# A change to a kernel

A Trainium2 kernel in Tile for eight cores. Each change is traced through the code before it is run; then its result is given, and at the end why.

## The inputs

From the reference program:

~~~python
D_MODEL = 2048
BATCH = 1
SEQ = 256
DEPTH = 2
N_MIXERS = 2
PLE_DIM = 256
CONV_K = 31
FFN_CONV_K = 3
D_FF = 5632
DIFF_HEAD_DIM = 128
DIFF_HEADS = D_MODEL // (2 * DIFF_HEAD_DIM)
Q_BLOCK = 128
N_CONV_LAYERS = (DEPTH + 1) // 2
N_ATTN_LAYERS = DEPTH // 2
RMS_EPS = 1e-6
LN_EPS = 1e-5
MASK_VALUE = -1e30
kernel_name = "hybrid_conformer_conv_diff_attn_convffn"
_drawn_inputs = setup_float32
def setup_float32(seed: int = 0) -> dict:
    key = jax.random.key(0)
    ks = jax.random.split(key, 32)
    D, F, dh = D_MODEL, D_FF, DIFF_HEAD_DIM
    na, nb = N_CONV_LAYERS, N_ATTN_LAYERS
    nrm = lambda k, shape, s: jax.random.normal(k, shape, jnp.float32) * s
    gain = lambda k, shape: 1.0 + 0.05 * jax.random.normal(k, shape, jnp.float32)
    return {
        "x": nrm(ks[0], (BATCH, SEQ, D), 1.0),
        "p": nrm(ks[1], (DEPTH, BATCH, SEQ, PLE_DIM), 1.0),
        "pre_mix_g": gain(ks[2], (DEPTH, D)),
        "post_mix_g": gain(ks[3], (DEPTH, D)),
        "conv_w_pw1": nrm(ks[4], (na, D, 2 * D), D ** -0.5),
        "conv_b_pw1": nrm(ks[5], (na, 2 * D), 0.02),
        "conv_w_dw": nrm(ks[6], (na, CONV_K, D), CONV_K ** -0.5),
        "conv_b_dw": nrm(ks[7], (na, D), 0.02),
        "conv_ln_g": gain(ks[8], (na, D)),
        "conv_ln_b": nrm(ks[9], (na, D), 0.02),
        "conv_w_pw2": nrm(ks[10], (na, D, D), D ** -0.5),
        "conv_b_pw2": nrm(ks[11], (na, D), 0.02),
        "attn_w_qkv": nrm(ks[12], (nb, D, 3 * D), D ** -0.5),
        "attn_lambda_q1": nrm(ks[13], (nb, dh), 0.1),
        "attn_lambda_k1": nrm(ks[14], (nb, dh), 0.1),
        "attn_lambda_q2": nrm(ks[15], (nb, dh), 0.1),
        "attn_lambda_k2": nrm(ks[16], (nb, dh), 0.1),
        "attn_subln_g": gain(ks[17], (nb, 2 * dh)),
        "attn_w_o": nrm(ks[18], (nb, D, D), D ** -0.5),
        "pre_ffn_g": gain(ks[19], (DEPTH, D)),
        "post_ffn_g": gain(ks[20], (DEPTH, D)),
        "ffn_w_in": nrm(ks[21], (DEPTH, D, 2 * F), D ** -0.5),
        "ffn_w_dw": nrm(ks[22], (DEPTH, FFN_CONV_K, 2 * F), FFN_CONV_K ** -0.5),
        "ffn_w_out": nrm(ks[23], (DEPTH, F, D), F ** -0.5),
        "ple_pre_g": gain(ks[24], (DEPTH, D)),
        "ple_w_gate": nrm(ks[25], (DEPTH, D, D), D ** -0.5),
        "ple_b_gate": nrm(ks[26], (DEPTH, D), 0.02),
        "ple_w_proj": nrm(ks[27], (DEPTH, PLE_DIM, D), PLE_DIM ** -0.5),
        "ple_post_g": gain(ks[28], (DEPTH, D)),
    }
def setup_float32(seed=0):
    import zlib
    import numpy as np
    out = dict(_drawn_inputs(seed))
    spreads = {}
    factors = {'attn_lambda_q1': 64.0,
     'attn_lambda_k1': 54.752,
     'attn_subln_g': 2.691,
     'ple_pre_g': 4.48,
     'ple_b_gate': 24.143,
     'attn_lambda_q2': 6.281,
     'attn_lambda_k2': 6.853}
    for name, (base, spread) in spreads.items():
        noise = np.random.default_rng([zlib.crc32(name.encode()), seed]).standard_normal(out[name].shape)
        drawn = base * np.exp(spread * noise) if base else spread * noise
        out[name] = __import__('jax').numpy.asarray(drawn.astype(out[name].dtype))
    for name, factor in factors.items():
        out[name] = (out[name] * factor).astype(out[name].dtype)
    return out
def setup_inputs():
    return {k: jnp.asarray(v).astype(jnp.bfloat16) for k, v in setup_float32(0).items()}
~~~

## The kernel

This version passes the check below. Parts that the changes do not touch are left out, as marked.

~~~python
import math
from concourse import mybir
import concourse.bass as bass
G = [list(range(8))]
X8 = ("core_a", "core_b", "hbm")
AF = mybir.ActivationFunctionType
OP = mybir.AluOpType
AX = mybir.AxisListType
BF = mybir.dt.bfloat16
FP = mybir.dt.float32
EPS = 1e-6
LN_EPS = 1e-5
KC = 16
LAMBDA_INIT = 0.8 - 0.6 * math.exp(-0.3 * 1)
def input_shard_spec():
    return {
        "conv_w_dw": (None, None, X8),
        "conv_b_dw": (None, X8),
        "conv_ln_g": (None, X8),
        "conv_ln_b": (None, X8),
        "conv_w_pw2": (None, X8, None),
        "attn_w_o": (None, X8, None),
# ... lines 23 to 27 left out
def kernel(tc, ins, outs):
    nc = tc.nc
    pid_s = nc.sync.partition_id()
    out_d = outs[0]
    from contextlib import ExitStack
    with ExitStack() as es:
        const = es.enter_context(tc.sbuf_pool(name="const", bufs=1))
        w8 = es.enter_context(tc.sbuf_pool(name="w8", bufs=16))
        gat = es.enter_context(tc.sbuf_pool(name="gat", bufs=2))
        wk = es.enter_context(tc.sbuf_pool(name="wk", bufs=2))
# ... lines 38 to 42 left out
        ident = const.tile([128, 128], BF, name="ident")
# ... lines 44 to 46 left out
        onesD = const.tile([128, 128], BF, name="onesD")
        nc.vector.memset(onesD[:], 1.0 / 2048)
        epsc = const.tile([128, 2], FP, name="epsc")
        nc.vector.memset(epsc[:, 0:1], EPS)
        nc.vector.memset(epsc[:, 1:2], LN_EPS)
        def unit(name, shape=None):
            return w8.tile([128] + (shape or [4096]), BF, tag="w8", name=name)
# ... lines 54 to 56 left out
        prow = init1[:, 2048:3072].rearrange("p (a b) -> p a b", a=4)
        lamrow = init1[:, 3072:3584].rearrange("p (a b) -> p a b", a=4)
        dwrow = init2[0:31, 0:256]
        fdrow = init2[0:6, 256:1664]
# ... lines 61 to 63 left out
        garow = [const.tile([96, 128], BF, name=f"garow{i}") for i in range(2)]
        gnames = ["pre_mix_g", "post_mix_g", "pre_ffn_g", "post_ffn_g", "ple_pre_g", "ple_post_g"]
        def load_gain(i):
            nc.scalar.dma_start(out=garow[i // 3][(i % 3) * 32:(i % 3) * 32 + 32, :],
                                in_=ins[gnames[i]].rearrange("l (c p) -> (l c) p", p=128))
        load_gain(0)
        nc.scalar.dma_start(out=dwrow, in_=ins["conv_w_dw"][0])
        lrow = const.tile([16, 128], BF, name="lrow")
        b2row = const.tile([16, 128], BF, name="b2row")
        r2 = lambda ap: ap.rearrange("l (j p) -> (l j) p", p=128)
        hist = []
        def wload(out, in_, pace=True):
            i = nc.sync.dma_start(out=out, in_=in_)
            if not pace:
                return
            if len(hist) >= 2:
                tc.add_manual_dep(i.ins, hist[-2].ins.name,
                                  mybir.DependencyInfo(mybir.DependencyClass.Sync, mybir.DependencyReason.DATA),
                                  reason="pace weight loads")
            hist.append(i)
        def cols(name, l, off, width, stepper, parts=2):
            t = unit(f"{name}{l}_{off}", [KC, width])
            src = ins[name][l].rearrange("(k p) f -> p k f", p=128)
            kp = KC // parts
            for u in range(parts):
                sl = src[:, u * kp:(u + 1) * kp, :]
                sl = sl[:, :, bass.ds(pid_s * stepper + off, width)] if stepper else sl[:, :, off:off + width]
                wload(t[:, u * kp:(u + 1) * kp, :], sl)
            return t
        def rows(name, l, starts):
            ts = []
            for i, st in enumerate(starts):
                if i % 2 == 0:
                    t = unit(f"{name}{l}_{st}", [2, 2048])
                wload(t[:, i % 2, :], ins[name][l, st:st + 128, :])
                ts.append(t[:, i % 2, :])
            return ts
        def load_win(l):
            ts = [cols("ffn_w_in", l, o, 256, 704) for o in (0, 5632, 256, 5632 + 256)]
            t = unit(f"win{l}_4", [KC, 256])
            src = ins["ffn_w_in"][l].rearrange("(k p) f -> p k f", p=128)
            for u in range(2):
                for d, so, n in ((0, 512, 192), (192, 5632 + 640, 64)):
                    wload(t[:, 8 * u:8 * u + 8, d:d + n], src[:, 8 * u:8 * u + 8, bass.ds(pid_s * 704 + so, n)])
            ts.append(t)
            ts.append(cols("ffn_w_in", l, 5632 + 512, 128, 704))
            return ts
        WOUT = [0, 128, 256, 384, 512, 576]
        pw1_src = ins["conv_w_pw1"][0].rearrange("(k p) f -> p k f", p=128)
        pw1 = [unit(f"pw1_{h}", [KC, 256]) for h in range(2)]
        for u in range(4):
            for h in range(2):
                wload(pw1[h][:, 4 * u:4 * u + 4, :],
                      pw1_src[:, 4 * u:4 * u + 4, bass.ds(pid_s * 256 + h * 2048, 256)])
        bp = ins["conv_b_pw1"]
        for h in range(2):
            nc.sync.dma_start(out=lrow[2 * h:2 * h + 2, :], in_=r2(bp[:, bass.ds(pid_s * 256 + h * 2048, 256)]))
        fdv = ins["ffn_w_dw"].rearrange("l k f -> (l k) f")
        for d, so, n in ((0, 0, 704), (704, 5632 + 640, 64), (768, 5632, 640)):
            nc.sync.dma_start(out=fdrow[:, d:d + n], in_=fdv[:, bass.ds(pid_s * 704 + so, n)])
        wproj = const.tile([128, 2, 2, 256], BF, name="wproj")
        for l in range(2):
            wload(wproj[:, l, :, :], ins["ple_w_proj"][l].rearrange("(k p) f -> p k f", p=128))
        pw2 = rows("conv_w_pw2", 0, [0, 128])
        mask = const.tile([128, 256], FP, name="mask")
# ... lines 129 to 131 left out
        ones256 = const.tile([128, 128], BF, name="ones256")
        nc.vector.memset(ones256[:], 1.0 / 256)
        onesF = const.tile([128, 16], FP, name="onesF")
        nc.vector.memset(onesF[:], 1.0)
        onesLN = const.tile([128, 128], FP, name="onesLN")
        nc.vector.memset(onesLN[:], 1.0 / (2048 * 16))
        msum = const.tile([128, 16], BF, name="msum")
        with nc.allow_low_precision(reason="0/1 selector"):
            nc.vector.tensor_reduce(out=msum[:], in_=ident[:].rearrange("p (r t) -> p t r", t=16), axis=AX.X, op=OP.add)
        def size(ap):
            n = 1
            for d in ap.shape[1:]:
                n *= d
            return n
        def A(out, in_, func, psum=False, **kw):
            ptr = sum(1 for k in ("bias", "scale") if k in kw and not isinstance(kw[k], (int, float)))
            return ("A", (size(out) + (61 if psum else 112)) / 1.2 + 93 * ptr,
                    lambda: nc.scalar.activation(out, in_, func, **kw))
        def V(name, *args, n=None, ptr=0, fast=False, **kw):
            n = size(args[0]) if n is None else n
            return ("V", (n / (2 if fast else 1) + 66) / 0.96 + 60 * ptr, lambda: getattr(nc.vector, name)(*args, **kw))
        def P(mms):
            cost = sum(max(27.0, size(m[2]) * 0.53) * (4 if m[2].dtype == FP else 1) for m in mms)
            def emit():
                for o, l, r, st, sp in mms:
                    nc.tensor.matmul(o, l, r, start=st, stop=sp)
            return ("P", cost, emit)
        def X(dst, src, nbytes, lag=0, **pat):
            def emit():
                with tc.collective(replica_groups=G, shared_outs=[dst], sems=1) as cc:
                    inc = cc.remote_dma_broadcast_einops(dst, src, remote_sem=cc.sems[0], **pat)
                    cc.wait_inc(cc.sems[0], inc, acquire=[dst])
            return ("X", nbytes / 360.0, emit, lag)
        SEM = 150.0
        clock = {"A": 0.0, "V": 0.0, "P": 0.0, "X": 0.0, "G": 0.0}
        events, free = {}, {"mm": [0.0, 0.0], "ch": [0.0, 0.0], "acc0": [0.0], "acc1": [0.0], "acc2": [0.0], "acc3": [0.0]}
        WEIGHTS_UNTIL, WEIGHT_QUEUE = 72000.0, 1500.0
        def run(gens):
            live = []
            seq = [0]
            def add(g, prio, ready):
                seq[0] += 1
                st = {"g": g, "prio": prio, "ready": ready, "ops": [], "end": ready, "id": seq[0], "wait": None}
                live.append(st)
                step(st)
            def step(st):
                while True:
                    try:
# ... lines 180 to 196 left out
                    elif k == "done":
                        events[it[1]] = st["ready"]
                    elif k in ("wait", "acq"):
                        st["wait"] = it
                        if not unblock(st):
# ... lines 202 to 248 left out
        gv = const.tile([128, 6, 2, KC], FP, name="gv")
        G_PREMIX, G_POSTMIX, G_PREFFN, G_POSTFFN, G_PLEPRE, G_PLEPOST = range(6)
        hst = [const.tile([128, KC, 16], FP, name=f"hst{i}") for i in range(2)]
        hT = [None, None]
        dwc = const.tile([128, 2, 31], FP, name="dwc")
# ... lines 254 to 256 left out
        lv = const.tile([128, 32], FP, name="lv")
        BA, BG, BDW, LNG, LNB, BGATE, SUBG, B2 = 0, 2, 4, 6, 8, 10, 14, 16
        lvh = const.tile([128, 16], FP, name="lvh")
        fdc = const.tile([128, 11, 6], FP, name="fdc")
        projh = const.tile([128, 2, 2, 256], BF, name="projh")
        lam2 = const.tile([128, 2], FP, name="lam2")
        lame = const.tile([128, 2], FP, name="lame")
        lams = const.tile([128, 4], FP, name="lams")
        lt = const.tile([128, 3], FP, name="lt")
        u_g = const.tile([128, 2, 30 + 256], BF, name="u_g")
        nc.vector.memset(u_g[:, :, 0:30], 0.0)
        z = const.tile([128, 11, 2 + 256], BF, name="z")
        nc.vector.memset(z[:, :, 0:2], 0.0)
        act = [const.tile([128, 6, 128], BF, name=f"act{i}") for i in range(2)]
        for hf in range(2):
            nc.vector.memset(act[hf][0:64, 5, :], 0.0)
        qT = const.tile([128, 2, 256], BF, name="qT")
        kT = const.tile([128, 2, 256], BF, name="kT")
        vt = const.tile([128, 2, 256], BF, name="vt")
        win = [load_win(0), None]
# ... lines 277 to 282 left out
        win[1] = load_win(1)
        wout[1] = rows("ffn_w_out", 1, WOUT)
        wgate[1] = cols("ple_w_gate", 1, 0, 256, 0)
        def bc_t(ap):
            return ap[:, None, :].to_broadcast([128, KC, 16])
        def bc_c(ap):
            return ap[:, :, None].to_broadcast([128, KC, 16])
        def chtile(name):
            return ps_ch.tile([128, 512], FP, tag="ch", name=name)
        def mmtile(name):
            return ps_mm.tile([128, 4, 128], FP, tag="mm", name=name)
        def recip1p(e):
            yield V("tensor_scalar_min", e, e, 1e18, fast=True)
            yield A(e, e, AF.Ln, bias=1.0)
            yield A(e, e, AF.Exp, scale=-1.0)
        def sig_mul(out, e, x):
            yield from recip1p(e)
            yield V("tensor_mul", out, x, e)
        def rstd_of(sq):
            yield ("acq", "ch")
            st = chtile("st")
            yield P([(st[:, 0:16], onesD[:], sq[:, c, :], c == 0, c == KC - 1) for c in range(KC)])
            r = sm.tile([128, 16], FP, tag="rstd", bufs=4, name="r")
            yield A(r[:], st[:, 0:16], AF.Ln, psum=True, bias=epsc[:, 0:1])
            yield ("rel", "ch")
            yield A(r[:], r[:], AF.Exp, scale=-0.5)
            return r
        def prenorm_gather(hf, gi, l):
            h = hst[hf]
            hg = sm.tile([128, KC, 16], FP, tag="hg", name="hg")
            sq = sm.tile([128, KC, 16], BF, tag="sq", name="sq")
            yield [A(sq[:], h[:], AF.Square), V("tensor_mul", hg[:], h[:], bc_c(gv[:, gi, l, :]))]
            r = yield from rstd_of(sq)
            hn = sm.tile([128, KC, 16], BF, tag="hn", name="hn")
            yield V("tensor_mul", hn[:], hg[:], bc_t(r[:]))
            g = gat.tile([128, 8, KC, 16], BF, tag=f"g{hf}", name=f"g{hf}", bufs=1)
            yield X(g[:], hn[:], 2048 * 256, repeat="R p c t -> S p R c t")
            hT[hf] = g
        def postnorm(hf, y, gi, l, psum=True):
            h = hst[hf]
            yg = sm.tile([128, KC, 16], FP, tag="yg", bufs=3, name="yg")
            sq = sm.tile([128, KC, 16], BF, tag="sq", name="sq")
            yield [A(sq[:], y, AF.Square, psum=psum), V("tensor_mul", yg[:], y, bc_c(gv[:, gi, l, :]))]
            if psum:
                yield ("rel", "ch")
            r = yield from rstd_of(sq)
            yield V("tensor_mul", yg[:], yg[:], bc_t(r[:]))
            yield V("tensor_add", h[:], h[:], yg[:])
        def evac(src, psb, n, key):
            o, i = src[:, n * 512:(n + 1) * 512], psb[n][:]
            yield V("tensor_copy", o, i) if n % 2 else A(o, i, AF.Copy, psum=True)
            yield ("rel", f"acc{n}")
            yield ("done", key + (n,))
        def row_parallel(key, hf, lhs, w, early=0, ready=None):
            src = wk.tile([128, 2048], BF, tag="a2a_s", name="a2a_s")
            psb = [None] * 4
            nk = len(lhs)
            def mms(n, ks):
                return P([(psb[n][:], lhs[k], w[k][:, n * 512:(n + 1) * 512], k == 0, k == nk - 1) for k in ks])
            for n in range(4):
                if early:
                    yield ("acq", f"acc{n}")
                    psb[n] = ps_acc.tile([128, 512], FP, tag=f"acc{n}", bufs=1, name=f"acc{n}")
                    yield mms(n, range(early))
            if ready:
                yield ("wait", ready)
            yield ("prio", 0.0 + 0.1 * hf)
            for n in range(4):
                if not early:
                    yield ("acq", f"acc{n}")
                    psb[n] = ps_acc.tile([128, 512], FP, tag=f"acc{n}", bufs=1, name=f"acc{n}")
                yield mms(n, range(early, nk))
                yield ("spawn", evac(src, psb, n, key), None)
                yield ("lag", -SEM)
            for n in range(4):
                yield ("wait", key + (n,))
            rx = wk.tile([128, 2048], BF, tag="a2a_r", name="a2a_r")
            yield X(rx[:], src[:], 4096 * 128, rearrange="R (S a) f -> S (R a) f", sizes={"S": 8, "R": 8, "a": 16})
            yield ("acq", "ch")
            yp = chtile("yp")
            y = yp[:, 0:256].rearrange("p (c t) -> p c t", t=16)
            yield P([(y[:, c, :], rx[:, c * 128:(c + 1) * 128], msum[:], True, True) for c in range(KC)])
            return y
        def stage0(hf):
# ... lines 367 to 377 left out
            yield V("tensor_copy", hst[hf][:].rearrange("p c t -> p (c t)"), yp[:, 0:256])
            yield ("rel", "ch")
            yield from prenorm_gather(hf, G_PREMIX, 0)
        def adma(out, in_):
            return ("A", 400.0, lambda: nc.scalar.dma_start(out=out, in_=in_))
        def gdma(out, in_):
            return ("G", 500.0, lambda: nc.gpsimd.dma_start(out=out, in_=in_))
        def prep_dw():
            yield ("lag", 5200)
            yield ("acq", "ch")
            pt = chtile("pt")
            yield P([(pt[:, j * 31:(j + 1) * 31], dwrow[:, j * 128:(j + 1) * 128], ident[0:31, 0:31], True, True) for j in range(2)])
            yield V("tensor_copy", dwc[:].rearrange("p a b -> p (a b)"), pt[:, 0:62])
            yield ("rel", "ch")
            for j in range(2):
                for a, b in ((0, 16), (16, 31)):
                    yield ("G", 2200.0, lambda: nc.gpsimd.affine_select(
                        out=diag[j][:, a:b, :], in_=dwc[:, j, a:b, None].to_broadcast([128, b - a, 128]),
                        compare_op=OP.is_equal, fill=0.0, base=0, pattern=[[0, b - a], [-1, 128]], channel_multiplier=1))
        def prep_vec():
            nc.gpsimd.dma_start(out=lrow[4:6, :], in_=r2(ins["conv_b_dw"]))
            nc.gpsimd.dma_start(out=lrow[6:8, :], in_=r2(ins["conv_ln_g"]))
            nc.gpsimd.dma_start(out=lrow[8:10, :], in_=r2(ins["conv_ln_b"]))
            nc.gpsimd.dma_start(out=lrow[10:14, :], in_=r2(ins["ple_b_gate"]))
            nc.gpsimd.dma_start(out=lrow[14:16, :], in_=r2(ins["attn_subln_g"]))
            yield ("lag", 9500)
            yield adma(b2row[:], ins["conv_b_pw2"].rearrange("l (c p) -> (l c) p", p=128))
            yield ("lag", 2500)
            yield ("acq", "ch")
            pt = chtile("pt")
            yield P([(pt[:, 0:16], lrow[:], ident[0:16, 0:16], True, True), (pt[:, 16:32], b2row[:], ident[0:16, 0:16], True, True)])
# ... lines 409 to 412 left out
            for i in range(1, 6):
                yield ("A", 400.0, lambda: load_gain(i))
            yield adma(prow, ins["p"].rearrange("l b (h t) d -> t (l b h) d", t=128))
            for i, n in enumerate(["attn_lambda_q1", "attn_lambda_k1", "attn_lambda_q2", "attn_lambda_k2"]):
                yield adma(lamrow[:, i, :], ins[n][0].partition_broadcast(128))
            yield ("lag", 4000)
            yield ("acq", "ch")
            pt = chtile("pt")
            yield P([(pt[:, 96 * i:96 * i + 96], garow[i][:], ident[0:96, 0:96], True, True) for i in range(2)])
# ... lines 422 to 429 left out
            for l in range(2):
                yield ("acq", "ch")
                pt = chtile("pt")
                yield P([(pt[:, k * 256 + h * 128:k * 256 + (h + 1) * 128], prow[:, l * 2 + h, k * 128:(k + 1) * 128], ident[:], True, True)
                         for h in range(2) for k in range(2)])
                pT = wk.tile([128, 2, 256], BF, tag="sg", bufs=4, name="pT")
                yield V("tensor_copy", pT[:].rearrange("p a b -> p (a b)"), pt[:])
                yield ("rel", "ch")
                yield ("acq", "ch")
                pt = chtile("pt")
                yield P([(pt[:, j * 256:(j + 1) * 256], wproj[:, l, k, j * 128:(j + 1) * 128], pT[:, k, :], k == 0, k == 1)
                         for j in range(2) for k in range(2)])
                yield A(projh[:, l, :, :].rearrange("p a b -> p (a b)"), pt[:], AF.Copy, psum=True)
                yield ("rel", "ch")
            ltmp = wk.tile([128, 2, 128], FP, tag="sg", bufs=4, name="ltmp")
            yield V("tensor_mul", ltmp[:], lamrow[:, 0::2, :], lamrow[:, 1::2, :])
            yield V("tensor_reduce", n=256, out=lam2[:], in_=ltmp[:], axis=AX.X, op=OP.add)
            yield A(lame[:], lam2[:], AF.Exp)
# ... lines 448 to 455 left out
        def hk(g, k):
            return g[:, :, k, :]
        def glu(hf, j, ps):
            th = wk.tile([128, 128], FP, tag="th", bufs=4, name="th")
            a2 = wk.tile([128, 128], FP, tag="th", bufs=4, name="a2")
            yield A(th[:], ps[2 + j], AF.Exp, psum=True, bias=lvh[:, BG + j:BG + j + 1], scale=-1.0)
            yield A(a2[:], ps[j], AF.Identity, psum=True, bias=lv[:, BA + j:BA + j + 1])
            yield ("done", ("gluev", hf, j))
            yield from sig_mul(u_g[:, j, 30 + hf * 128:30 + (hf + 1) * 128], th[:], a2[:])
            yield ("done", ("glu", hf, j))
        def pw1_glu(hf):
            def mms(c4, ks):
                return P([(ps[c4], pw1[c4 // 2][:, k, (c4 % 2) * 128:(c4 % 2 + 1) * 128], hk(hT[hf], k), k == 0, k == KC - 1) for k in ks])
            if hf == 0:
                for n in range(4):
                    yield ("acq", f"acc{n}")
                psb = [ps_acc.tile([128, 512], FP, tag=f"acc{n}", bufs=1, name=f"pw1a{n}") for n in range(4)]
                ps = [b[:, 0:128] for b in psb]
                for q in range(4):
                    for c4 in (2, 0, 3, 1):
                        yield mms(c4, range(4 * q, 4 * q + 4))
            else:
                yield ("acq", "mm")
                psb = mmtile("pw1ps")
                ps = [psb[:, n, :] for n in range(4)]
                for c4 in (2, 0, 3, 1):
                    for q in range(2):
                        yield mms(c4, range(8 * q, 8 * q + 8))
            for j in range(2):
                yield ("spawn", glu(hf, j, ps), 0.5 + 0.1 * hf)
            for j in range(2):
                yield ("wait", ("gluev", hf, j))
            if hf == 0:
                for n in range(4):
                    yield ("rel", f"acc{n}")
            else:
                yield ("rel", "mm")
        def conv31(hf):
            u = wk.tile([128, 2, 2, 128], FP, tag="facc", bufs=3, name="uc")
            yield ("acq", "mm")
            ps = mmtile("cvps")
            for j in range(2):
                yield ("wait", ("glu", hf, j))
                yield ("wait", ("glu", 0, j))
                for a, b in ((0, 8), (8, 16), (16, 24), (24, 31)):
                    yield P([(ps[:, j, :], diag[j][:, t, :], u_g[:, j, hf * 128 + t:hf * 128 + t + 128], t == 0, t == 30) for t in range(a, b)])
            for j in range(2):
                yield A(u[:, 0, j, :], ps[:, j, :], AF.Identity, psum=True, bias=lv[:, BDW + j:BDW + j + 1])
            yield ("rel", "mm")
            yield ("prio", 0.0 + 0.1 * hf)
            yield V("tensor_mul", u[:, 1, :, :], u[:, 0, :, :], u[:, 0, :, :])
            yield ("acq", "ch")
            st = chtile("lnst")
            yield P([(st[0:16, 0:256], onesF[:], u[:, :, j, :], j == 0, j == 1) for j in range(2)])
            ss = wk.tile([16, 256], FP, tag="lnx", bufs=3, name="ss")
            yield V("tensor_copy", ss[:], st[0:16, 0:256])
            yield ("rel", "ch")
            sr = wk.tile([128, 256], FP, tag="lnx", bufs=3, name="sr")
            yield X(sr[:], ss[:], 1024 * 128, repeat="R p f -> S (R p) f")
            yield ("acq", "ch")
            st = chtile("lnt")
            yield P([(st[:, 0:256], onesLN[:], sr[:], True, True)])
            m = wk.tile([128, 3, 128], FP, tag="lnm", name="lnm")
            yield V("tensor_copy", m[:, 0, :], st[:, 0:128])
            yield V("tensor_mul", m[:, 1, :], m[:, 0, :], m[:, 0, :])
            yield V("tensor_sub", m[:, 2, :], st[:, 128:256], m[:, 1, :])
            yield ("rel", "ch")
            yield V("tensor_scalar_max", m[:, 2, :], m[:, 2, :], 0.0, fast=True)
            yield A(m[:, 2, :], m[:, 2, :], AF.Ln, bias=epsc[:, 1:2])
            v = wk.tile([128, 2, 128], FP, tag="sg", bufs=4, name="lnv")
            yield [A(m[:, 2, :], m[:, 2, :], AF.Exp, scale=-0.5),
                   V("tensor_sub", v[:], u[:, 0, :, :], m[:, 0:1, :].to_broadcast([128, 2, 128]))]
            yield V("tensor_mul", v[:], v[:], m[:, 2:3, :].to_broadcast([128, 2, 128]))
            s = wk.tile([128, 2, 128], BF, tag="h5", bufs=8, name="lns")
            yield [A(v[:, j, :], v[:, j, :], AF.Identity, bias=lv[:, LNB + j:LNB + j + 1], scale=lv[:, LNG + j:LNG + j + 1]) for j in range(2)]
            e = wk.tile([128, 2, 128], FP, tag="sg", bufs=4, name="lne")
            yield A(e[:], v[:], AF.Exp, scale=-1.0)
            yield from sig_mul(s[:], e[:], v[:])
            y = yield from row_parallel(("pw2", hf), hf, [s[:, j, :] for j in range(2)], pw2)
            yb = sm.tile([128, KC, 16], FP, tag="yg", bufs=3, name="yb")
            yield V("tensor_add", yb[:], y, bc_c(lv[:, B2:B2 + 16]))
            yield ("rel", "ch")
            yield from postnorm(hf, yb[:], G_POSTMIX, 0, psum=False)
        GROUPS = [[0, 5, 1, 6], [2, 7, 3, 8], [4, 9, 10]]
        def ffn_group(l, hf, gi, ps, key):
# ... lines 541 to 548 left out
            acc = wk.tile([128, 4, 128], FP, tag="facc", bufs=3, name="facc")
            for i, ct in enumerate(grp):
                yield A(acc[:, i, :], ps[:, i, :], AF.Copy, psum=True, scale=fdc[:, ct, l * 3 + 2:l * 3 + 3])
                yield ("lag", -SEM)
            yield ("rel", "mm")
            for t in range(2):
                for i, ct in enumerate(grp):
                    yield V("scalar_tensor_tensor", acc[:, i, :], z[:, zo + i, o + t:o + t + 128], fdc[:, ct, l * 3 + t:l * 3 + t + 1], acc[:, i, :],
                            OP.mult, OP.add, ptr=1)
                    yield ("lag", -SEM)
            yield ("lag", SEM)
            sg = wk.tile([128, 2, 128], FP, tag="sg", bufs=4, name="sg")
            if gi < 2:
                yield [A(sg[:], acc[:, 0::2, :], AF.Exp, scale=-1.0),
                       V("tensor_mul", acc[:, 1::2, :], acc[:, 0::2, :], acc[:, 1::2, :])]
                yield from sig_mul(act[hf][:, 2 * gi:2 * gi + 2, :], sg[:], acc[:, 1::2, :])
            else:
                sh = wk.tile([128, 128], FP, tag="th", bufs=4, name="sh")
                yield [A(sg[:, 0, :], acc[:, 0, :], AF.Exp, scale=-1.0), A(sg[64:128, 1, :], acc[0:64, 2, :], AF.Exp, scale=-1.0),
                       A(sh[64:128, :], acc[0:64, 2, :], AF.Copy),
                       V("tensor_mul", acc[:, 1, :], acc[:, 0, :], acc[:, 1, :])]
                yield V("tensor_mul", sh[64:128, :], sh[64:128, :], acc[64:128, 2, :])
# ... lines 571 to 575 left out
                yield A(sg[64:128, 1, :], sg[64:128, 1, :], AF.Exp, scale=-1.0)
                yield V("tensor_mul", act[hf][:, 4, :], acc[:, 1, :], sg[:, 0, :])
                yield V("tensor_mul", act[hf][64:128, 5, :], sh[64:128, :], sg[64:128, 1, :])
            yield ("done", key + (gi,))
        def ffn(l, hf):
            key = ("ffn", l, hf)
            yield ("prio", 3.0 + 0.1 * hf)
            for gi, grp in enumerate(GROUPS):
                yield ("acq", "mm")
                ps = mmtile("wips")
                for i, ct in enumerate(grp):
                    for q in range(2):
                        mms = []
                        for k in range(8 * q, 8 * q + 8):
                            if ct == 10:
                                lhs = win[l][4][:, k, 128:256]
                            else:
                                j = ct % 5
                                lhs = win[l][2 * (j // 2) + ct // 5][:, k, (j % 2) * 128:(j % 2 + 1) * 128]
                            mms.append((ps[:, i, :], lhs, hk(hT[hf], k), k == 0, k == KC - 1))
                        yield P(mms)
                        yield ("lag", -SEM)
                yield ("spawn", ffn_group(l, hf, gi, ps, key), 2.0 + 0.1 * hf)
            yield ("done", key)
            yield ("wait", key + (1,))
            return (yield from row_parallel(key + ("out",), hf, [act[hf][:, k, :] for k in range(6)], wout[l], early=4, ready=key + (2,)))
        def ple_gate(l, hf, j, ps, src, key):
            th = wk.tile([128, 128], FP, tag="th", bufs=4, name="th")
            yield A(th[:], ps[:, j, :], AF.Exp, psum=True, bias=lvh[:, BGATE + 2 * l + j:BGATE + 2 * l + j + 1], scale=-1.0)
            yield from recip1p(th[:])
            yield V("tensor_mul", src[:, :, j, :], projh[:, l, j, hf * 128:(hf + 1) * 128].rearrange("p (s t) -> p s t", t=16),
                    th[:].rearrange("p (s t) -> p s t", t=16))
            yield ("done", key + (j,))
        def ple(l, hf):
            key = ("ple", l, hf)
            yield ("prio", 0.2 + 0.1 * hf)
            yield ("acq", "mm")
            ps = mmtile("plps")
            src = wk.tile([128, 8, 2, 16], BF, tag="h5", bufs=8, name="pl_s")
            for j in range(2):
                yield P([(ps[:, j, :], wgate[l][:, k, j * 128:(j + 1) * 128], hk(hT[hf], k), k == 0, k == KC - 1) for k in range(KC)])
                yield ("spawn", ple_gate(l, hf, j, ps, src, key), None)
                yield ("lag", -SEM)
            for j in range(2):
                yield ("wait", key + (j,))
            yield ("rel", "mm")
            rx = wk.tile([128, 8, 32], BF, tag="h5", bufs=8, name="pl_r")
            yield X(rx[:], src[:].rearrange("p s j t -> p s (j t)"), 512 * 128, rearrange="R p S f -> S p R f")
            y = rx[:].rearrange("p r (j t) -> p (r j) t", t=16)
            yield from postnorm(hf, y, G_PLEPOST, l, psum=False)
        scale = 128 ** -0.5
        def vpath(hf, pv):
            pvv = pv[:].rearrange("p a b -> p (a b)")
            vT = wk.tile([128, 2, 128], BF, tag="h5", bufs=8, name="vT")
            yield A(vT[:], pv[:, 0:2, :], AF.Copy, psum=True)
            yield ("rel", "mm")
            yield ("acq", "ch")
            pt = chtile("vtps")
            yield P([(pt[:, j * 128:(j + 1) * 128], vT[:, j, :], ident[:], True, True) for j in range(2)])
            yield V("tensor_copy", vt[:, hf, :], pt[:, 0:256])
            yield ("rel", "ch")
            yield ("done", ("v", hf))
        def qkcopy(hf, ps):
            sl = slice(hf * 128, (hf + 1) * 128)
            yield [V("tensor_copy", qT[:, :, sl], ps[:, 0:2, :]), A(kT[:, :, sl], ps[:, 2:4, :], AF.Copy, psum=True)]
            yield ("rel", "mm")
            yield ("done", ("qk", hf))
        def softmax(hf):
# ... lines 644 to 649 left out
            ps = ps_mm.tile([128, 2, 256], FP, tag="mm", name="scps")
            yield P([(ps[:, c, 0:kw], qT[:, c, hf * 128:(hf + 1) * 128], kT[:, c, 0:kw], True, True) for c in range(2)])
            s = wk.tile([128, 2, 256], FP, tag="facc", bufs=3, name="s")
            yield V("tensor_add", s[:, :, 0:kw], ps[:, :, 0:kw], mask[:, None, 256 - kw:256].to_broadcast([128, 2, kw]))
            yield ("rel", "mm")
            mx = wk.tile([128, 2], FP, tag="mx", name="mx")
            yield V("tensor_reduce", n=2 * kw, out=mx[:], in_=s[:, :, 0:kw], axis=AX.X, op=OP.max)
            yield V("tensor_scalar_mul", mx[:], mx[:], -scale)
            sm_ = wk.tile([128, 2], FP, tag="smx", name="smx")
            yield [A(s[:, c, 0:kw], s[:, c, 0:kw], AF.Exp, bias=mx[:, c:c + 1], scale=scale, accum_out=sm_[:, c:c + 1]) for c in range(2)]
            rc = wk.tile([128, 2], FP, tag="rc", name="rc")
# ... lines 661 to 663 left out
            wt = wk.tile([128, 256], BF, tag="h5", bufs=8, name="wt")
            yield V("scalar_tensor_tensor", wt[:, 0:kw], s[:, 0, 0:kw], rc[:, 0:1], s[:, 1, 0:kw], OP.mult, OP.add, ptr=1)
            yield ("acq", "ch")
            tp = chtile("tps")
            yield P([(tp[:, b * 128:(b + 1) * 128], wt[:, b * 128:(b + 1) * 128], ident[:], True, True) for b in range(nk)])
            wT = wk.tile([128, 2, 128], BF, tag="h5", bufs=8, name="wT")
# ... lines 670 to 674 left out
        def attention(hf):
# ... lines 676 to 702 left out
            sq = wk.tile([128, 2, 128], BF, tag="h5", bufs=8, name="osq")
            og = wk.tile([128, 2, 128], FP, tag="sg", bufs=4, name="og")
# ... lines 705 to 710 left out
            r = wk.tile([128, 1, 128], FP, tag="th", bufs=4, name="orstd")
            yield A(r[:, 0, :], st[:, 0:128], AF.Ln, psum=True, bias=lams[:, 3:4])
            yield ("rel", "ch")
            yield A(r[:, 0, :], r[:, 0, :], AF.Exp, scale=-0.5)
            oT = wk.tile([128, 2, 128], BF, tag="h5", bufs=8, name="oT")
            yield V("tensor_mul", oT[:], og[:], r[:].to_broadcast([128, 2, 128]))
            return (yield from row_parallel(("wo", hf), hf, [oT[:, j, :] for j in range(2)], wo))
        def final_evac(ob, ps, n, key):
            o, i = ob[:, n * 512:(n + 1) * 512], ps[0:16, :]
            yield V("tensor_copy", o, i) if n % 2 else A(o, i, AF.Copy, psum=True)
            yield ("rel", f"acc{n}")
            yield ("done", key + (n,))
        def final(hf):
            ho = sm.tile([128, KC, 16], BF, tag="hn", name="ho")
            yield V("tensor_copy", ho[:], hst[hf][:], fast=True)
            ob = wk.tile([16, 2048], BF, tag="a2a_s", name="ob")
            key = ("fin", hf)
            for n in range(4):
                yield ("acq", f"acc{n}")
                ps = ps_acc.tile([128, 512], FP, tag=f"acc{n}", bufs=1, name="fin")
# ... lines 731 to 735 left out
            rx = wk.tile([128, 2048], BF, tag="a2a_r", name="a2a_f")
# ... lines 737 to 760 left out
        E_ = mybir.EngineType
# ... lines 762 to 764 left out
~~~

## The check

Each version is built for the chip and then run in the instruction-level simulator with its race detector on. The run must end, and the outputs must be finite and agree with the reference within bounds. A version can fail by a data race, a semaphore race, a deadlock, NaN or inf, wrong values, a read of memory that it has not written, or a refusal by the build. The simulator fills memory that was never written with NaN and refuses most reads of bytes that still belong to an earlier tile. Tile gives a tile its slot at its first write; tiles of one tag take their slots in the order in which the code first writes them, while other ready work may be reordered; a deadlock over slots is found when the kernel is built.

## Change 1, to the kernel above

~~~diff
--- before.py
+++ after.py
@@ -64,7 +64,7 @@
         garow = [const.tile([96, 128], BF, name=f"garow{i}") for i in range(2)]
         gnames = ["pre_mix_g", "post_mix_g", "pre_ffn_g", "post_ffn_g", "ple_pre_g", "ple_post_g"]
         def load_gain(i):
-            nc.scalar.dma_start(out=garow[i // 3][(i % 3) * 32:(i % 3) * 32 + 32, :],
+            (nc.sync if i else nc.scalar).dma_start(out=garow[i // 3][(i % 3) * 32:(i % 3) * 32 + 32, :],
                                 in_=ins[gnames[i]].rearrange("l (c p) -> (l c) p", p=128))
         load_gain(0)
         nc.scalar.dma_start(out=dwrow, in_=ins["conv_w_dw"][0])
@@ -99,29 +99,40 @@
                 ts.append(t[:, i % 2, :])
             return ts
         def load_win(l):
-            ts = [cols("ffn_w_in", l, o, 256, 704) for o in (0, 5632, 256, 5632 + 256)]
-            t = unit(f"win{l}_4", [KC, 256])
+            ts = [cols("ffn_w_in", l, o, 256, 704) for o in (0, 5632)]
             src = ins["ffn_w_in"][l].rearrange("(k p) f -> p k f", p=128)
-            for u in range(2):
-                for d, so, n in ((0, 512, 192), (192, 5632 + 640, 64)):
-                    wload(t[:, 8 * u:8 * u + 8, d:d + n], src[:, 8 * u:8 * u + 8, bass.ds(pid_s * 704 + so, n)])
-            ts.append(t)
-            ts.append(cols("ffn_w_in", l, 5632 + 512, 128, 704))
+            for h in range(2):
+                for w, parts in ((512, ((0, 256, 448), (448, 5632 + 640, 64))), (384, ((0, 5632 + 256, 384),))):
+                    t = unit(f"win{l}_{h}_{w}", [8, w])
+                    for d, so, n in parts:
+                        step = 4 if n > 64 else 8
+                        for u in range(0, 8, step):
+                            wload(t[:, u:u + step, d:d + n], src[:, 8 * h + u:8 * h + u + step, bass.ds(pid_s * 704 + so, n)])
+                    ts.append(t)
             return ts
         WOUT = [0, 128, 256, 384, 512, 576]
         pw1_src = ins["conv_w_pw1"][0].rearrange("(k p) f -> p k f", p=128)
         pw1 = [unit(f"pw1_{h}", [KC, 256]) for h in range(2)]
+        bp = ins["conv_b_pw1"]
+        for h in range(2):
+            nc.sync.dma_start(out=lrow[2 * h:2 * h + 2, :], in_=r2(bp[:, bass.ds(pid_s * 256 + h * 2048, 256)]))
+        fdv = ins["ffn_w_dw"].rearrange("l k f -> (l k) f")
+        wproj = const.tile([128, 2, 2, 256], BF, name="wproj")
         for u in range(4):
             for h in range(2):
                 wload(pw1[h][:, 4 * u:4 * u + 4, :],
                       pw1_src[:, 4 * u:4 * u + 4, bass.ds(pid_s * 256 + h * 2048, 256)])
-        bp = ins["conv_b_pw1"]
-        for h in range(2):
-            nc.sync.dma_start(out=lrow[2 * h:2 * h + 2, :], in_=r2(bp[:, bass.ds(pid_s * 256 + h * 2048, 256)]))
-        fdv = ins["ffn_w_dw"].rearrange("l k f -> (l k) f")
-        for d, so, n in ((0, 0, 704), (704, 5632 + 640, 64), (768, 5632, 640)):
-            nc.sync.dma_start(out=fdrow[:, d:d + n], in_=fdv[:, bass.ds(pid_s * 704 + so, n)])
-        wproj = const.tile([128, 2, 2, 256], BF, name="wproj")
+            if u == 0:
+                nc.sync.dma_start(out=b2row[:], in_=ins["conv_b_pw2"].rearrange("l (c p) -> (l c) p", p=128))
+                for i in range(1, 6):
+                    load_gain(i)
+            elif u == 1:
+                for d, so, n in ((0, 0, 704), (704, 5632 + 640, 64), (768, 5632, 640)):
+                    nc.sync.dma_start(out=fdrow[:, d:d + n], in_=fdv[:, bass.ds(pid_s * 704 + so, n)])
+            elif u == 2:
+                for i, n in enumerate(["attn_lambda_q1", "attn_lambda_k1", "attn_lambda_q2", "attn_lambda_k2"]):
+                    nc.sync.dma_start(out=lamrow[:, i, :], in_=ins[n][0].partition_broadcast(128))
+        nc.sync.dma_start(out=prow, in_=ins["p"].rearrange("l b (h t) d -> t (l b h) d", t=128))
         for l in range(2):
             wload(wproj[:, l, :, :], ins["ple_w_proj"][l].rearrange("(k p) f -> p k f", p=128))
         pw2 = rows("conv_w_pw2", 0, [0, 128])
@@ -164,7 +175,8 @@
             return ("X", nbytes / 360.0, emit, lag)
         SEM = 150.0
         clock = {"A": 0.0, "V": 0.0, "P": 0.0, "X": 0.0, "G": 0.0}
-        events, free = {}, {"mm": [0.0, 0.0], "ch": [0.0, 0.0], "acc0": [0.0], "acc1": [0.0], "acc2": [0.0], "acc3": [0.0]}
+        events, free = {}, {"mm": [0.0, 0.0], "ch": [0.0, 0.0], "acc0": [0.0], "acc1": [0.0], "acc2": [0.0], "acc3": [0.0],
+                        "th": [0.0] * 5, "sg": [0.0] * 4, "facc": [0.0] * 3}
         WEIGHTS_UNTIL, WEIGHT_QUEUE = 72000.0, 1500.0
         def run(gens):
             live = []
@@ -378,10 +390,6 @@
             yield V("tensor_copy", hst[hf][:].rearrange("p c t -> p (c t)"), yp[:, 0:256])
             yield ("rel", "ch")
             yield from prenorm_gather(hf, G_PREMIX, 0)
-        def adma(out, in_):
-            return ("A", 400.0, lambda: nc.scalar.dma_start(out=out, in_=in_))
-        def gdma(out, in_):
-            return ("G", 500.0, lambda: nc.gpsimd.dma_start(out=out, in_=in_))
         def prep_dw():
             yield ("lag", 5200)
             yield ("acq", "ch")
@@ -401,7 +409,6 @@
             nc.gpsimd.dma_start(out=lrow[10:14, :], in_=r2(ins["ple_b_gate"]))
             nc.gpsimd.dma_start(out=lrow[14:16, :], in_=r2(ins["attn_subln_g"]))
             yield ("lag", 9500)
-            yield adma(b2row[:], ins["conv_b_pw2"].rearrange("l (c p) -> (l c) p", p=128))
             yield ("lag", 2500)
             yield ("acq", "ch")
             pt = chtile("pt")
@@ -410,12 +417,7 @@
             yield ("rel", "ch")
             yield V("tensor_scalar_mul", lvh[:], lv[:, 0:16], -1.0)
             yield V("tensor_scalar_mul", lv[:, SUBG:SUBG + 2], lv[:, SUBG:SUBG + 2], 1.0 - LAMBDA_INIT)
-            for i in range(1, 6):
-                yield ("A", 400.0, lambda: load_gain(i))
-            yield adma(prow, ins["p"].rearrange("l b (h t) d -> t (l b h) d", t=128))
-            for i, n in enumerate(["attn_lambda_q1", "attn_lambda_k1", "attn_lambda_q2", "attn_lambda_k2"]):
-                yield adma(lamrow[:, i, :], ins[n][0].partition_broadcast(128))
-            yield ("lag", 4000)
+            yield ("lag", 10000)
             yield ("acq", "ch")
             pt = chtile("pt")
             yield P([(pt[:, 96 * i:96 * i + 96], garow[i][:], ident[0:96, 0:96], True, True) for i in range(2)])
@@ -432,6 +434,7 @@
                 pt = chtile("pt")
                 yield P([(pt[:, k * 256 + h * 128:k * 256 + (h + 1) * 128], prow[:, l * 2 + h, k * 128:(k + 1) * 128], ident[:], True, True)
                          for h in range(2) for k in range(2)])
+                yield ("acq", "sg")
                 pT = wk.tile([128, 2, 256], BF, tag="sg", bufs=4, name="pT")
                 yield V("tensor_copy", pT[:].rearrange("p a b -> p (a b)"), pt[:])
                 yield ("rel", "ch")
@@ -439,11 +442,14 @@
                 pt = chtile("pt")
                 yield P([(pt[:, j * 256:(j + 1) * 256], wproj[:, l, k, j * 128:(j + 1) * 128], pT[:, k, :], k == 0, k == 1)
                          for j in range(2) for k in range(2)])
+                yield ("rel", "sg")
                 yield A(projh[:, l, :, :].rearrange("p a b -> p (a b)"), pt[:], AF.Copy, psum=True)
                 yield ("rel", "ch")
+            yield ("acq", "sg")
             ltmp = wk.tile([128, 2, 128], FP, tag="sg", bufs=4, name="ltmp")
             yield V("tensor_mul", ltmp[:], lamrow[:, 0::2, :], lamrow[:, 1::2, :])
             yield V("tensor_reduce", n=256, out=lam2[:], in_=ltmp[:], axis=AX.X, op=OP.add)
+            yield ("rel", "sg")
             yield A(lame[:], lam2[:], AF.Exp)
             yield V("tensor_sub", lt[:, 0:1], lame[:, 1:2], lame[:, 0:1])
             yield V("tensor_scalar_add", lt[:, 0:1], lt[:, 0:1], -LAMBDA_INIT)
@@ -456,13 +462,17 @@
         def hk(g, k):
             return g[:, :, k, :]
         def glu(hf, j, ps):
-            th = wk.tile([128, 128], FP, tag="th", bufs=4, name="th")
-            a2 = wk.tile([128, 128], FP, tag="th", bufs=4, name="a2")
+            yield ("acq", "th")
+            yield ("acq", "th")
+            th = wk.tile([128, 128], FP, tag="th", bufs=5, name="th")
+            a2 = wk.tile([128, 128], FP, tag="th", bufs=5, name="a2")
             yield A(th[:], ps[2 + j], AF.Exp, psum=True, bias=lvh[:, BG + j:BG + j + 1], scale=-1.0)
             yield A(a2[:], ps[j], AF.Identity, psum=True, bias=lv[:, BA + j:BA + j + 1])
             yield ("done", ("gluev", hf, j))
             yield from sig_mul(u_g[:, j, 30 + hf * 128:30 + (hf + 1) * 128], th[:], a2[:])
             yield ("done", ("glu", hf, j))
+            yield ("rel", "th")
+            yield ("rel", "th")
         def pw1_glu(hf):
             def mms(c4, ks):
                 return P([(ps[c4], pw1[c4 // 2][:, k, (c4 % 2) * 128:(c4 % 2 + 1) * 128], hk(hT[hf], k), k == 0, k == KC - 1) for k in ks])
@@ -491,6 +501,7 @@
             else:
                 yield ("rel", "mm")
         def conv31(hf):
+            yield ("acq", "facc")
             u = wk.tile([128, 2, 2, 128], FP, tag="facc", bufs=3, name="uc")
             yield ("acq", "mm")
             ps = mmtile("cvps")
@@ -522,15 +533,20 @@
             yield ("rel", "ch")
             yield V("tensor_scalar_max", m[:, 2, :], m[:, 2, :], 0.0, fast=True)
             yield A(m[:, 2, :], m[:, 2, :], AF.Ln, bias=epsc[:, 1:2])
+            yield ("acq", "sg")
             v = wk.tile([128, 2, 128], FP, tag="sg", bufs=4, name="lnv")
             yield [A(m[:, 2, :], m[:, 2, :], AF.Exp, scale=-0.5),
                    V("tensor_sub", v[:], u[:, 0, :, :], m[:, 0:1, :].to_broadcast([128, 2, 128]))]
+            yield ("rel", "facc")
             yield V("tensor_mul", v[:], v[:], m[:, 2:3, :].to_broadcast([128, 2, 128]))
             s = wk.tile([128, 2, 128], BF, tag="h5", bufs=8, name="lns")
             yield [A(v[:, j, :], v[:, j, :], AF.Identity, bias=lv[:, LNB + j:LNB + j + 1], scale=lv[:, LNG + j:LNG + j + 1]) for j in range(2)]
+            yield ("acq", "sg")
             e = wk.tile([128, 2, 128], FP, tag="sg", bufs=4, name="lne")
             yield A(e[:], v[:], AF.Exp, scale=-1.0)
             yield from sig_mul(s[:], e[:], v[:])
+            yield ("rel", "sg")
+            yield ("rel", "sg")
             y = yield from row_parallel(("pw2", hf), hf, [s[:, j, :] for j in range(2)], pw2)
             yb = sm.tile([128, KC, 16], FP, tag="yg", bufs=3, name="yb")
             yield V("tensor_add", yb[:], y, bc_c(lv[:, B2:B2 + 16]))
@@ -546,6 +562,7 @@
             yield ("done", ("z", l, hf, gi))
             if hf:
                 yield ("wait", ("z", l, 0, gi))
+            yield ("acq", "facc")
             acc = wk.tile([128, 4, 128], FP, tag="facc", bufs=3, name="facc")
             for i, ct in enumerate(grp):
                 yield A(acc[:, i, :], ps[:, i, :], AF.Copy, psum=True, scale=fdc[:, ct, l * 3 + 2:l * 3 + 3])
@@ -557,13 +574,15 @@
                             OP.mult, OP.add, ptr=1)
                     yield ("lag", -SEM)
             yield ("lag", SEM)
+            yield ("acq", "sg")
             sg = wk.tile([128, 2, 128], FP, tag="sg", bufs=4, name="sg")
             if gi < 2:
                 yield [A(sg[:], acc[:, 0::2, :], AF.Exp, scale=-1.0),
                        V("tensor_mul", acc[:, 1::2, :], acc[:, 0::2, :], acc[:, 1::2, :])]
                 yield from sig_mul(act[hf][:, 2 * gi:2 * gi + 2, :], sg[:], acc[:, 1::2, :])
             else:
-                sh = wk.tile([128, 128], FP, tag="th", bufs=4, name="sh")
+                yield ("acq", "th")
+                sh = wk.tile([128, 128], FP, tag="th", bufs=5, name="sh")
                 yield [A(sg[:, 0, :], acc[:, 0, :], AF.Exp, scale=-1.0), A(sg[64:128, 1, :], acc[0:64, 2, :], AF.Exp, scale=-1.0),
                        A(sh[64:128, :], acc[0:64, 2, :], AF.Copy),
                        V("tensor_mul", acc[:, 1, :], acc[:, 0, :], acc[:, 1, :])]
@@ -576,7 +595,10 @@
                 yield A(sg[64:128, 1, :], sg[64:128, 1, :], AF.Exp, scale=-1.0)
                 yield V("tensor_mul", act[hf][:, 4, :], acc[:, 1, :], sg[:, 0, :])
                 yield V("tensor_mul", act[hf][64:128, 5, :], sh[64:128, :], sg[64:128, 1, :])
+                yield ("rel", "th")
             yield ("done", key + (gi,))
+            yield ("rel", "sg")
+            yield ("rel", "facc")
         def ffn(l, hf):
             key = ("ffn", l, hf)
             yield ("prio", 3.0 + 0.1 * hf)
@@ -587,11 +609,13 @@
                     for q in range(2):
                         mms = []
                         for k in range(8 * q, 8 * q + 8):
+                            wl, j = win[l], ct % 5
                             if ct == 10:
-                                lhs = win[l][4][:, k, 128:256]
+                                lhs = wl[2 + 2 * (k // 8)][:, k % 8, 384:512]
+                            elif j < 2:
+                                lhs = wl[ct // 5][:, k, j * 128:(j + 1) * 128]
                             else:
-                                j = ct % 5
-                                lhs = win[l][2 * (j // 2) + ct // 5][:, k, (j % 2) * 128:(j % 2 + 1) * 128]
+                                lhs = wl[2 + 2 * (k // 8) + ct // 5][:, k % 8, (j - 2) * 128:(j - 1) * 128]
                             mms.append((ps[:, i, :], lhs, hk(hT[hf], k), k == 0, k == KC - 1))
                         yield P(mms)
                         yield ("lag", -SEM)
@@ -600,11 +624,13 @@
             yield ("wait", key + (1,))
             return (yield from row_parallel(key + ("out",), hf, [act[hf][:, k, :] for k in range(6)], wout[l], early=4, ready=key + (2,)))
         def ple_gate(l, hf, j, ps, src, key):
-            th = wk.tile([128, 128], FP, tag="th", bufs=4, name="th")
+            yield ("acq", "th")
+            th = wk.tile([128, 128], FP, tag="th", bufs=5, name="th")
             yield A(th[:], ps[:, j, :], AF.Exp, psum=True, bias=lvh[:, BGATE + 2 * l + j:BGATE + 2 * l + j + 1], scale=-1.0)
             yield from recip1p(th[:])
             yield V("tensor_mul", src[:, :, j, :], projh[:, l, j, hf * 128:(hf + 1) * 128].rearrange("p (s t) -> p s t", t=16),
                     th[:].rearrange("p (s t) -> p s t", t=16))
+            yield ("rel", "th")
             yield ("done", key + (j,))
         def ple(l, hf):
             key = ("ple", l, hf)
@@ -649,6 +675,7 @@
             yield ("acq", "mm")
             ps = ps_mm.tile([128, 2, 256], FP, tag="mm", name="scps")
             yield P([(ps[:, c, 0:kw], qT[:, c, hf * 128:(hf + 1) * 128], kT[:, c, 0:kw], True, True) for c in range(2)])
+            yield ("acq", "facc")
             s = wk.tile([128, 2, 256], FP, tag="facc", bufs=3, name="s")
             yield V("tensor_add", s[:, :, 0:kw], ps[:, :, 0:kw], mask[:, None, 256 - kw:256].to_broadcast([128, 2, kw]))
             yield ("rel", "mm")
@@ -663,6 +690,7 @@
             yield V("tensor_scalar_mul", s[:, 1, 0:kw], s[:, 1, 0:kw], rc[:, 1:2], ptr=1)
             wt = wk.tile([128, 256], BF, tag="h5", bufs=8, name="wt")
             yield V("scalar_tensor_tensor", wt[:, 0:kw], s[:, 0, 0:kw], rc[:, 0:1], s[:, 1, 0:kw], OP.mult, OP.add, ptr=1)
+            yield ("rel", "facc")
             yield ("acq", "ch")
             tp = chtile("tps")
             yield P([(tp[:, b * 128:(b + 1) * 128], wt[:, b * 128:(b + 1) * 128], ident[:], True, True) for b in range(nk)])
@@ -701,6 +729,7 @@
             op_ = mmtile("ops")
             yield P([(op_[:, j, :], vt[:, b, j * 128:(j + 1) * 128], wT[:, b, :], b == 0, b == nk - 1) for j in range(2) for b in range(nk)])
             sq = wk.tile([128, 2, 128], BF, tag="h5", bufs=8, name="osq")
+            yield ("acq", "sg")
             og = wk.tile([128, 2, 128], FP, tag="sg", bufs=4, name="og")
             yield [A(sq[:], op_[:, 0:2, :], AF.Square, psum=True),
                    V("tensor_mul", og[:], op_[:, 0:2, :], lv[:, SUBG:SUBG + 2, None].to_broadcast([128, 2, 128]))]
@@ -708,12 +737,15 @@
             yield ("acq", "ch")
             st = chtile("ost")
             yield P([(st[:, 0:128], ones256[:], sq[:, j, :], j == 0, j == 1) for j in range(2)])
-            r = wk.tile([128, 1, 128], FP, tag="th", bufs=4, name="orstd")
+            yield ("acq", "th")
+            r = wk.tile([128, 1, 128], FP, tag="th", bufs=5, name="orstd")
             yield A(r[:, 0, :], st[:, 0:128], AF.Ln, psum=True, bias=lams[:, 3:4])
             yield ("rel", "ch")
             yield A(r[:, 0, :], r[:, 0, :], AF.Exp, scale=-0.5)
             oT = wk.tile([128, 2, 128], BF, tag="h5", bufs=8, name="oT")
             yield V("tensor_mul", oT[:], og[:], r[:].to_broadcast([128, 2, 128]))
+            yield ("rel", "th")
+            yield ("rel", "sg")
             return (yield from row_parallel(("wo", hf), hf, [oT[:, j, :] for j in range(2)], wo))
         def final_evac(ob, ps, n, key):
             o, i = ob[:, n * 512:(n + 1) * 512], ps[0:16, :]
~~~

### Trace

1. The hunks in order.
 - `load_gain`: gains 1 to 5 move to the sync queue; `garow` rows unchanged.
 - `load_win`: two `[16,256]` tiles, then per k-half a `[8,512]` and a `[8,384]` tile, tag `w8`.
 - Prologue: loads of `lrow[0:4]`, `b2row`, the gains, `fdrow`, `lamrow` and `prow` are placed around the `pw1` loads on sync; `wproj` is declared earlier.
 - `free` gains `th` (5), `sg` (4), `facc` (3).
 - `adma`, `gdma` and the scalar loads in `prep_vec` go; one lag becomes 10000.
 - `acq`/`rel` pairs are added in `prep_vec`, `glu`, `conv31`, `ffn_group`, `ple_gate`, `softmax`, `attention`; tag `th` becomes `bufs=5`.
 - `ffn` takes its weights by new indices.

2. Do the win tiles hold the columns the matmuls name? `ts[0]` and `ts[1]` hold gate and up columns 0 to 255. For h=0, `ts[2]` has d 0..447 = gate 256..703 and d 448..511 = up 640..703; `ts[3]` is up 256..639. For h=1 these are `ts[4]` and `ts[5]`.
 - ct=0, k=0: `wl[0][:,0,0:128]`, gate 0..127.
 - ct=2, k=7: index 2+0+0, row 7, 0:128, gate 256..383.
 - ct=9, k=8: j=4, index 2+2+1=5, row 0, 256:384, up 512..639.
 - ct=10, k=15: index 4, row 7, 384:512, which is gate 640..703 followed by up 640..703. The old tile had 128:256 = gate 640..703 (512+128) then up 640..703.
 The mapping is the same, including the mixed tile.

3. Is every byte of those tiles written? The 448 part has step 4: u=0 and 4 cover rows 0..7. The 64 part has step 8: one load. The 384 part has step 4: two loads. The source row is 8h+u, so h=1, u=4 gives 12..15. Widths sum to 448+64=512 and 384. Per partition 8*512=4096 elements, exactly the unit size.

4. Does the `w8` order change? Old count per `load_win`: four cols, one mixed, one 128-wide, so six. New: two plus four, so six. Later tiles keep their places in the order in which the tag's tiles are first written. Tiles 0 and 1 finish with group [0,5,1,6]; the other four finish by group [4,9,10], and none of those groups reads a `win[1]` tile. A load waiting for a slot waits on matmuls that do not depend on it. Pacing makes a load wait on one two earlier in `hist`, an earlier sync instruction, so no cycle forms.

5. Does a moved load precede its readers, under names that exist? `lrow` and `b2row` are declared before `hist`; `prow`, `lamrow` and `fdrow` come from `init1` and `init2` above. All six gains, `b2row`, `prow`, `lamrow` and `fdrow` are traced before the generators run, hence before the transposes in `prep_vec`. The Trainium skill's DMA page says a queue does not order completion; only a full semaphore count does. Tile tracks these tile accesses and emits those waits, so the readers do not need the lag of 10000 for their data; it matters to the emission order. `partition_broadcast` is a repeated source, which the same page allows, and plain copies are legal from SP.

6. `fdrow` ranges: 0..703, 704..767, 768..1407, and 1664−256 = 1408 columns. Complete. `prow` is written whole by the same expression. Remaining uses of `adma` and `gdma`: every printed call of `adma` is removed, and `gdma` has none printed; the unprinted lines do not settle more.

7. Is any `rel` ahead of the last use?
 - `facc` in `conv31` follows the `tensor_sub` reading `u`, after the product and `lnst` matmuls.
 - `pT` is released after the projection matmuls; `ltmp` after its reduction.
 - `v` and `e` go after `sig_mul`, `th`/`a2` after theirs.
 - `acc` and `sg` in `ffn_group` go at its end, `sh` after its product.
 - `s` goes after `wt`; `og` and `r` after `oT`.
 A `rel` is bookkeeping anyway; the tile slot is freed by real accessors. Each new first write is therefore emitted behind the last access of a tile that gives it a slot.

8. Can the bookkeeping stall on `th`? Each `glu` takes two of five. At most four glus exist: each holding one leaves a fifth, which lets one finish and release two. `sh`, `ple_gate` and `orstd` take one each and then need no further pool entry to reach their release. No cycle.

9. Can `sg` stall? `conv31` takes `v` then `e`; two halves need four, with four present. If both hold `v` and `prep_vec` holds `pT`, one is left, and one half ends with it. `prep_vec` with `pT` then needs `ch`; `conv31` holds no `ch` while taking `sg`, so `ch` turns over. `attention` holds `og` while taking `ch` and `th`, both of which drain. Closed.

10. Can `facc` and `mm` cross? `conv31` holds `facc` and asks for `mm`; `ffn_group` and `softmax` hold `mm` and ask for `facc`. Two convs hold at most two of three `facc`. The third serves an hf 0 group, which asks next for `sg` and `th`, then releases. An hf 1 group asks only after `("z", l, 0, gi)`, so it does not keep `facc` while waiting for hf 0. `softmax` runs in the attention layer, after the convs of its own half; the other half's conv still leaves an entry. No circle found.

11. Mixed buffer counts: printed `th` tiles all say 5, `sg` 4, `facc` 3. The added slot costs 512 bytes per partition; the whole total cannot be formed from the printed lines. New operands are only slices of bf16 SBUF weights, partition dim 128, legal for TensorE. PSUM groups still start at k=0 and stop at k=15 in one region per ct, issued consecutively by ct within a bank.

12. The parts of `run`, `step` and `unblock` that handle the new keys are left out; the printed form passes any `acq` to `unblock`, and nothing printed ties it to old names.

13. Forecast: no fault followed from a step. The riskiest new access is the ct=10 read `wl[2 + 2 * (k // 8)][:, k % 8, 384:512]`, closed by parts `(0, 256, 448), (448, 5632 + 640, 64)`. The residual risk is a slot cycle from the altered emission order in tags without bookkeeping, such as `h5`. A pass is expected.

Verdict before the run: it passes the check (chance of passing: 82 in 100).

### Result

The version passed the check.

## Why change 1 passed

A near version deadlocked:

~~~text
concourse.bass_interp.DeadlockException: Deadlock detected!
Tile th_550 (needed by I-561, InstActivation from kernel.py::160) is waiting for a slot of tag 'th' (without tag= or offset=, a tile's tag is its name) of pool 'wk' (bufs=4); all of that tag's slots are held by a2_539, a2_541, th_538, th_540.
[cut]
~~~

From that version to this one (the hunks that bear on the fault; 14 others are left out):

~~~diff
--- before.py
+++ after.py
@@ -176,5 +176,6 @@
         SEM = 150.0
         clock = {"A": 0.0, "V": 0.0, "P": 0.0, "X": 0.0, "G": 0.0}
-        events, free = {}, {"mm": [0.0, 0.0], "ch": [0.0, 0.0], "acc0": [0.0], "acc1": [0.0], "acc2": [0.0], "acc3": [0.0]}
+        events, free = {}, {"mm": [0.0, 0.0], "ch": [0.0, 0.0], "acc0": [0.0], "acc1": [0.0], "acc2": [0.0], "acc3": [0.0],
+                        "th": [0.0] * 5, "sg": [0.0] * 4, "facc": [0.0] * 3}
         WEIGHTS_UNTIL, WEIGHT_QUEUE = 72000.0, 1500.0
         def run(gens):
@@ -458,6 +463,8 @@
             return g[:, :, k, :]
         def glu(hf, j, ps):
-            th = wk.tile([128, 128], FP, tag="th", bufs=4, name="th")
-            a2 = wk.tile([128, 128], FP, tag="th", bufs=4, name="a2")
+            yield ("acq", "th")
+            yield ("acq", "th")
+            th = wk.tile([128, 128], FP, tag="th", bufs=5, name="th")
+            a2 = wk.tile([128, 128], FP, tag="th", bufs=5, name="a2")
             yield A(th[:], ps[2 + j], AF.Exp, psum=True, bias=lvh[:, BG + j:BG + j + 1], scale=-1.0)
             yield A(a2[:], ps[j], AF.Identity, psum=True, bias=lv[:, BA + j:BA + j + 1])
@@ -465,4 +472,6 @@
             yield from sig_mul(u_g[:, j, 30 + hf * 128:30 + (hf + 1) * 128], th[:], a2[:])
             yield ("done", ("glu", hf, j))
+            yield ("rel", "th")
+            yield ("rel", "th")
         def pw1_glu(hf):
             def mms(c4, ks):
~~~

The weak place is tag `th`. Each `glu` takes a `th` and an `a2`, so the two glus of one half fill four slots. Their last reads come only in `yield from sig_mul(...)`, as a `tensor_scalar_min`, a Ln, an Exp and a `tensor_mul`.

In the near version nothing stops `run` from emitting another tile's first write before those. Its message shows this: th_550, needed by the Activation I-561, waits while th_538, a2_539, th_540 and a2_541 hold all four slots. Likely th_550 is the next half's `glu`. Likely I-561 stands on the Scalar queue ahead of the holders' remaining Ln and Exp.

Now `yield ("acq", "th")` twice precedes the first write, and both `yield ("rel", "th")` follow `sig_mul`. A later first write is thus emitted only once the count shows a slot whose last access is already emitted. `"th": [0.0] * 5` matches `bufs=5`. The fifth slot alone would not hold a third glu's pair.

The rule comes from the message and from the way Tile releases a tile, which depends on all of its accessors: a slot passes on after its holder's last access. The earlier passing kernel had no such line; only its emission order protected it. It also charged 11 scalar loads at 400.0 each, whose removal likely shifted that order (not run).

On a chip. No chip run of this version is shown, and a pass in the simulator leaves that open.

The trace in hindsight. The forecast was right. Steps 7 and 8 decided it: step 7 gives the emission order, and step 8 counts four glus against five entries, which recounts correctly. 

Step 13 chose the ct=10 weight read as the riskiest access; the near version's run points to the `th` first write, which steps 7 and 8 had already covered. Step 9 left out that `prep_vec` holds `ch` while asking for `sg`. `conv31` and `ffn_group` ask for no `ch` while they hold `sg`, and the pass settles the rest. Step 12 rested on the left-out parts of `run`, `step` and `unblock`. The pass settles that doubt and the one about `h5` for this build.

To carry over. When a change moves work off an engine in a kernel whose emitter interleaves generators, check for each shared tag that a tile's first write cannot be emitted before the slot holders' last accesses. Check too that the emitter's count equals `bufs`.
